# Output stage: the final norm gain after it is loaded, and tuning constants folded into the merge and w_out loading loop

A Trainium2 kernel in Tile, reviewed for correctness before it was run.

## The reference

~~~python
import math
import jax, jax.numpy as jnp
from jax import lax
import numpy as np
D_MODEL = 1024
BATCH = 1
SEQ = 1024
DEPTH = 1
ROPE_THETA = 10000.0
RMS_EPS = 1e-6
NEG_INF = -1e30
MLA_HEADS = 8
MLA_Q_RANK = 256
MLA_KV_RANK = 128
MLA_NOPE_DIM = 64
MLA_ROPE_DIM = 32
MLA_V_DIM = 64
MLA_QK_DIM = MLA_NOPE_DIM + MLA_ROPE_DIM
MLA_WIDTH = MLA_HEADS * MLA_V_DIM
Q_BLOCK = 128
DIL_CONFIGS = ((128, 1), (512, 4), (2048, 16))
DIL_GROUPS = len(DIL_CONFIGS)
DIL_HEADS_PER_GROUP = 8
DIL_HEAD_DIM = 64
DIL_HEADS = DIL_GROUPS * DIL_HEADS_PER_GROUP
DIL_QKV_WIDTH = DIL_HEADS * DIL_HEAD_DIM
DIL_WIDTH = DIL_HEADS_PER_GROUP * DIL_HEAD_DIM
IN_SPLITS = (MLA_Q_RANK, MLA_KV_RANK, MLA_ROPE_DIM, MLA_WIDTH,
             DIL_QKV_WIDTH, DIL_QKV_WIDTH, DIL_QKV_WIDTH, DIL_WIDTH,
             D_MODEL, D_MODEL)
IN_WIDTH = sum(IN_SPLITS)
kernel_name = "hybrid_mla_dilated_gated_encoder"
def rmsnorm(x, g):
    xf = x.astype(jnp.float32)
    xf = xf * lax.rsqrt(jnp.mean(xf * xf, axis=-1, keepdims=True) + RMS_EPS)
    return xf.astype(x.dtype) * g
def rope(t, positions):
    dim = t.shape[-1]
    inv_freq = ROPE_THETA ** (-jnp.arange(0, dim, 2, dtype=jnp.float32) / dim)
    ang = positions.astype(jnp.float32)[..., None] * inv_freq
    ang = jnp.concatenate([ang, ang], axis=-1)[:, :, None, :]
    cos, sin = jnp.cos(ang).astype(t.dtype), jnp.sin(ang).astype(t.dtype)
    t1, t2 = t[..., : dim // 2], t[..., dim // 2:]
    rot = jnp.concatenate([-t2, t1], axis=-1)
    return t * cos + rot * sin
def mla_attention(c_q, c_kv, k_rope, positions, q_norm_g, kv_norm_g, w_uq, w_ukv):
    B, S, _ = c_q.shape
    q = (rmsnorm(c_q, q_norm_g) @ w_uq).reshape(B, S, MLA_HEADS, MLA_QK_DIM)
    q = jnp.concatenate([q[..., :MLA_NOPE_DIM], rope(q[..., MLA_NOPE_DIM:], positions)], axis=-1)
    q = q * (MLA_QK_DIM ** -0.5)
    kv = (rmsnorm(c_kv, kv_norm_g) @ w_ukv).reshape(B, S, MLA_HEADS, MLA_NOPE_DIM + MLA_V_DIM)
    k_nope, v = kv[..., :MLA_NOPE_DIM], kv[..., MLA_NOPE_DIM:]
    k_pe = rope(k_rope[:, :, None, :], positions)
    k = jnp.concatenate([k_nope, jnp.broadcast_to(k_pe, (B, S, MLA_HEADS, MLA_ROPE_DIM))], axis=-1)
    n_blk = S // Q_BLOCK
    qb = q.reshape(B, n_blk, Q_BLOCK, MLA_HEADS, MLA_QK_DIM).transpose(1, 0, 2, 3, 4)
    def one_block(q_blk):
        s = jnp.einsum('bqhd,bkhd->bhqk', q_blk, k).astype(jnp.float32)
        p = jax.nn.softmax(s, axis=-1).astype(v.dtype)
        return jnp.einsum('bhqk,bkhd->bqhd', p, v)
    out = lax.map(one_block, qb)
    return out.transpose(1, 0, 2, 3, 4).reshape(B, S, MLA_WIDTH)
def dilated_group(q, k, v, dilation, side):
    B, S, H, D = q.shape
    L = S // dilation
    nb = -(-L // side)
    Lp = nb * side
    def to_sub(t):
        t = t.reshape(B, L, dilation, H, D).transpose(0, 2, 3, 1, 4)
        return jnp.pad(t, ((0, 0), (0, 0), (0, 0), (0, Lp - L), (0, 0)))
    def neighbourhood(t):
        tp = jnp.pad(t, ((0, 0), (0, 0), (0, 0), (side, side), (0, 0)))
        tb = tp.reshape(B, dilation, H, nb + 2, side, D)
        return jnp.concatenate([tb[:, :, :, :-2], tb[:, :, :, 1:-1], tb[:, :, :, 2:]], axis=4)
    qb = to_sub(q).reshape(B, dilation, H, nb, side, D)
    kb = neighbourhood(to_sub(k))
    vb = neighbourhood(to_sub(v))
    a = jnp.arange(side)[:, None]
    c = jnp.arange(3 * side)[None, :]
    key_pos = (jnp.arange(nb)[:, None, None] - 1) * side + c[None]
    valid = (c >= a)[None] & (c <= a + 2 * side)[None] & (key_pos >= 0) & (key_pos < L)
    s = jnp.einsum('brhnqd,brhnkd->brhnqk', qb, kb).astype(jnp.float32) * (D ** -0.5)
    s = jnp.where(valid, s, NEG_INF)
    m = jnp.max(s, axis=-1, keepdims=True)
    p = jnp.exp(s - m)
    den = jnp.sum(p, axis=-1)
    o = jnp.einsum('brhnqk,brhnkd->brhnqd', p.astype(v.dtype), vb).astype(jnp.float32) / den[..., None]
    lse = m[..., 0] + jnp.log(den)
    o = o.reshape(B, dilation, H, Lp, D)[:, :, :, :L].transpose(0, 3, 1, 2, 4).reshape(B, S, H, D)
    lse = lse.reshape(B, dilation, H, Lp)[:, :, :, :L].transpose(0, 3, 1, 2).reshape(B, S, H)
    return o, lse
def dilated_mixture(q, k, v, positions):
    B, S, _ = q.shape
    q = rope(q.reshape(B, S, DIL_HEADS, DIL_HEAD_DIM), positions)
    k = rope(k.reshape(B, S, DIL_HEADS, DIL_HEAD_DIM), positions)
    v = v.reshape(B, S, DIL_HEADS, DIL_HEAD_DIM)
    outs, lses = [], []
    for g, (window, dilation) in enumerate(DIL_CONFIGS):
        sl = slice(g * DIL_HEADS_PER_GROUP, (g + 1) * DIL_HEADS_PER_GROUP)
        o, lse = dilated_group(q[:, :, sl], k[:, :, sl], v[:, :, sl], dilation, window // (2 * dilation))
        outs.append(o)
        lses.append(lse)
    outs = jnp.stack(outs, axis=0)
    alpha = jax.nn.softmax(jnp.stack(lses, axis=0), axis=0)
    out = jnp.sum(alpha[..., None] * outs, axis=0)
    return out.reshape(B, S, DIL_WIDTH).astype(q.dtype)
def hybrid_layer(x, positions, attn_norm_g, w_in, b_gate, mla_q_norm_g, mla_kv_norm_g,
                 w_uq, w_ukv, w_o_mla, w_o_dil, w_out):
    h = rmsnorm(x, attn_norm_g)
    proj = h @ w_in
    split_points = [int(p) for p in np.cumsum(IN_SPLITS)[:-1]]
    (c_q, c_kv, k_rope, z_mla, q_dil, k_dil, v_dil, z_dil,
     g_mla, g_dil) = jnp.split(proj, split_points, axis=-1)
    a_out = mla_attention(c_q, c_kv, k_rope, positions, mla_q_norm_g, mla_kv_norm_g, w_uq, w_ukv)
    y_mla = (a_out * jax.nn.silu(z_mla)) @ w_o_mla
    d_out = dilated_mixture(q_dil, k_dil, v_dil, positions)
    y_dil = (d_out * jax.nn.silu(z_dil)) @ w_o_dil
    gate_mla = jax.nn.sigmoid(g_mla + b_gate[:D_MODEL])
    gate_dil = jax.nn.sigmoid(g_dil + b_gate[D_MODEL:])
    merged = gate_mla * y_mla + gate_dil * y_dil
    return x + merged @ w_out
def setup_inputs(seed: int = 0) -> dict:
    key = jax.random.key(seed)
    ks = jax.random.split(key, 14)
    f32 = jnp.float32
    def normal(k, shape, fan_in):
        return jax.random.normal(k, shape, f32) * fan_in ** -0.5
    def gain(k, shape):
        return 1.0 + 0.02 * jax.random.normal(k, shape, f32)
    x = jax.random.normal(ks[0], (BATCH, SEQ, D_MODEL), f32)
    positions = jnp.broadcast_to(jnp.arange(SEQ, dtype=jnp.int32)[None, :], (BATCH, SEQ))
    return {
        "x": x,
        "positions": positions,
        "attn_norm_g": gain(ks[1], (DEPTH, D_MODEL)),
        "w_in": normal(ks[2], (DEPTH, D_MODEL, IN_WIDTH), D_MODEL),
        "b_gate": 0.02 * jax.random.normal(ks[3], (DEPTH, 2 * D_MODEL), f32),
        "mla_q_norm_g": gain(ks[4], (DEPTH, MLA_Q_RANK)),
        "mla_kv_norm_g": gain(ks[5], (DEPTH, MLA_KV_RANK)),
        "w_uq": normal(ks[6], (DEPTH, MLA_Q_RANK, MLA_HEADS * MLA_QK_DIM), MLA_Q_RANK),
        "w_ukv": normal(ks[7], (DEPTH, MLA_KV_RANK, MLA_HEADS * (MLA_NOPE_DIM + MLA_V_DIM)), MLA_KV_RANK),
        "w_o_mla": normal(ks[8], (DEPTH, MLA_WIDTH, D_MODEL), MLA_WIDTH),
        "w_o_dil": normal(ks[9], (DEPTH, DIL_WIDTH, D_MODEL), DIL_WIDTH),
        "w_out": normal(ks[10], (DEPTH, D_MODEL, D_MODEL), D_MODEL),
        "final_norm_g": gain(ks[11], (D_MODEL,)),
    }
def reference(x, positions, attn_norm_g, w_in, b_gate, mla_q_norm_g, mla_kv_norm_g,
              w_uq, w_ukv, w_o_mla, w_o_dil, w_out, final_norm_g):
    h = x
    for layer in range(DEPTH):
        h = hybrid_layer(h, positions, attn_norm_g[layer], w_in[layer], b_gate[layer],
                         mla_q_norm_g[layer], mla_kv_norm_g[layer], w_uq[layer], w_ukv[layer],
                         w_o_mla[layer], w_o_dil[layer], w_out[layer])
    return rmsnorm(h, final_norm_g)
_drawn_inputs = setup_inputs
def setup_inputs(seed=0):
    import zlib
    import numpy as np
    out = dict(_drawn_inputs(seed))
    spreads = {}
    factors = {'attn_norm_g': 8.0,
     'b_gate': 21.74,
     'mla_q_norm_g': 8.0,
     'mla_kv_norm_g': 8.0,
     'final_norm_g': 8.012}
    for name, (base, spread) in spreads.items():
        noise = np.random.default_rng([zlib.crc32(name.encode()), seed]).standard_normal(out[name].shape)
        drawn = base * np.exp(spread * noise) if base else spread * noise
        out[name] = __import__('jax').numpy.asarray(drawn.astype(out[name].dtype))
    for name, factor in factors.items():
        out[name] = (out[name] * factor).astype(out[name].dtype)
    return out
~~~

## The kernel before

This version gave wrong values:

~~~text
output 0 (1, 1024, 1024): relative error 2.000e+00 (under 2e-2 is asked for); farthest at (0, 103, 865): -41.14009475708008 for 41.14002227783203
~~~

Parts that the change does not touch are left out, as marked.

~~~python
from contextlib import ExitStack
import numpy as np
import concourse.bacc as bacc
import concourse.bass as bass
import concourse.tile as tile
from concourse import mybir
from concourse.bass_utils import run_bass_kernel_spmd
F32 = mybir.dt.float32
F32R = mybir.dt.float32r
I32 = mybir.dt.int32
AF = mybir.ActivationFunctionType
ALU = mybir.AluOpType
AX = mybir.AxisListType
PSUM = bass.MemoryType.PSUM
DRAM = bass.MemoryType.DRAM
S = 1024
D = 1024
EPS = 1e-6
NEG = -8e30
MAGIC = 12582912.0
INV_2PI = 0.15915493667125702
C_2PI = (6.28125, 0.0019350051879882812, 3.019915981956753e-07, 2.5579538487363607e-12)
PI_LO = 3.1415925
QK_SCALE = float(np.float32(96.0 ** -0.5))
FIRST_FEED = 19
FEED = (1.9, 1.35, 1.2, 1.25, 2, 3, 1.1, 1.1)
BR_POOL = False
WO_STEP = 1
NG = 5
NB_BC = 4
NB_A = 6
NB_S, NB_PT, NB_PJ, NB_AV = 4, 2, 1, 1
DIL = (1, 4, 16)
T_ZM, T_QK = 0, 24
def run_all(gen):
    while True:
        try:
            next(gen)
        except StopIteration as e:
            return e.value
class Net:
    def __init__(self, tc, a):
        self.tc, self.nc, self.a = tc, tc.nc, a
        self.owed = 0.0
    def feed(self, n):
        self.owed += n
        while self.owed >= 1:
            self.owed -= 1
            with self.tc.issue_after(self.anchor.ins):
                next(self.fill, None)
    def dma(self, out, in_):
        out, in_ = (x.bitcast(F32) if x.dtype == F32R else x for x in (out, in_))
        self.nc.sync.dma_start(out=out, in_=in_)
    def mm3(self, out, lh, ll, rh, rl, start, stop):
        mm = self.nc.tensor.matmul
        mm(out, lh, rh, start=start, stop=False)
        mm(out, lh, rl, start=False, stop=False)
        return mm(out, ll, rh, start=False, stop=stop)
    def split(self, raw, h, l, sub):
        self.nc.scalar.copy(out=h, in_=raw)
        sub.tensor_tensor(out=l, in0=raw, in1=h.bitcast(F32), op=ALU.subtract)
    def wtile(self, src, wp=None, n=8):
        raw = self.wp.tile([128, 8, 128], F32, name="w_raw")
        wp = wp or self.wp
        h = wp.tile([128, 8, 128], F32R, name="w_h")
        l = wp.tile([128, 8, 128], F32R, name="w_l")
        self.dma(raw[:, :n], src)
        self.split(raw[:, :n], h[:, :n], l[:, :n], self.nc.gpsimd)
        return h, l
    def proj_half(self, w, half, pool):
        return run_all(self.proj_steps(w, half, pool))
    def proj_steps(self, w, half, pool):
        ps = pool.tile([128, 512], F32, name="pj")
# ... lines 74 to 79 left out
    def constants(self, cp):
        nc, a = self.nc, self.a
        t = cp.tile([128, 1], F32, name="warm")
        nc.vector.memset(t, 0.0)
        nc.scalar.activation(out=t, in_=t, func=AF.Square)
        c = cp.tile([128, 156], F32, name="consts")
        self.dma(c, a["consts"])
        self.ident, self.ga, self.gq, self.hb, self.iv = c[:, 0:128], c[:, 128:136], c[:, 136:139], c[:, 139:155], c[:64, 155:156]
    def rsqrt(self, x, scale, pool, n):
        v = self.nc.vector
        i = pool.tile([128, n], I32, name="rs_i")
        y, u = (pool.tile([128, n], F32, name=f"rs_{c}") for c in "yu")
        v.tensor_scalar(out=x, in0=x, scalar1=scale, scalar2=EPS, op0=ALU.mult, op1=ALU.add)
        v.tensor_scalar(out=i, in0=x.bitcast(I32), scalar1=1, scalar2=None, op0=ALU.arith_shift_right)
        v.tensor_scalar(out=y.bitcast(I32), in0=i, scalar1=-1.0, scalar2=float(0x5F3759DF), op0=ALU.mult, op1=ALU.add)
        for _ in range(3):
# ... lines 96 to 99 left out
    def rsqrt_half(self, x, pool):
        v = self.nc.vector
        y, u = (pool.tile([128, 1], F32, name=f"rs_{c}") for c in "yu")
# ... lines 103 to 107 left out
    def load_x(self, half, kc, xp):
        nc = self.nc
        c = slice(half * 512, half * 512 + 512)
        x = xp.tile([128, 512], F32, name="x_t", bufs=6)
# ... lines 112 to 115 left out
    def latent_proj(self, lp, wl, xp, pj):
        nc, a = self.nc, self.a
        v = nc.vector
        h = wl.tile([128, 8, 416], F32R, name="wl_h")
        l = wl.tile([128, 8, 416], F32R, name="wl_l")
        self.lat = lp.tile([128, 8, 448], F32, name="lat")
        self.lss = lp.tile([128, 2, 8], F32, name="lat_ss")
        nc.gpsimd.memset(self.lat[:, :, 384:448], 0.0)
        for half in range(2):
            ps = [pj.tile([128, 512], F32, name="pj") for _ in range(4)]
            todo = []
            for kc in range(8):
                self.load_x(half, kc, xp)
                if half == 0:
                    raw = wl.tile([128, 416], F32, name="wl_raw", bufs=3)
                    self.dma(raw, a["wl"][kc])
                    self.split(raw, h[:, kc], l[:, kc], nc.gpsimd if kc % 2 else v)
                for t in range(4):
                    todo.append((kc, t))
# ... lines 135 to 139 left out
            for t in range(4):
                i = 4 * half + t
                junk = xp.tile([128, 256], F32, name="x_junk", bufs=2)
# ... lines 143 to 146 left out
            if half == 0:
                v.tensor_scalar(out=self.hb, in0=self.hb, scalar1=0.5, scalar2=None, op0=ALU.mult)
    def token_factors(self, xp, pp):
        nc, a = self.nc, self.a
        ss = xp.tile([128, 8], F32, name="x_ss", bufs=1)
        for t in range(8):
            x = xp.tile([128, D], F32, name="x_in")
# ... lines 154 to 157 left out
        pt = pp.tile([128, 512], F32, name="pj")
        nc.tensor.transpose(pt[:8, :128], y, self.ident)
        row = xp.tile([8, 128], F32, name="x_row", bufs=1)
# ... lines 161 to 165 left out
    def tables(self, tp):
        nc, a = self.nc, self.a
        v = nc.vector
        pi = tp.tile([64, S], I32, name="pos_i", bufs=1)
        self.dma(pi, a["positions"].partition_broadcast(64))
        ang = tp.tile([64, S], F32, name="ang", bufs=1)
        v.tensor_copy(ang, pi)
        v.tensor_scalar(out=ang, in0=ang, scalar1=self.iv, scalar2=None, op0=ALU.mult)
        k = tp.tile([64, S], F32, name="pos_i", bufs=1)
        v.tensor_scalar(out=k, in0=ang, scalar1=INV_2PI, scalar2=MAGIC, op0=ALU.mult, op1=ALU.add)
        v.tensor_scalar(out=k, in0=k, scalar1=-MAGIC, scalar2=None, op0=ALU.add)
        for c in C_2PI:
            v.scalar_tensor_tensor(out=ang, in0=k, scalar=-float(np.float32(c)), in1=ang, op0=ALU.mult, op1=ALU.add)
        v.tensor_scalar(out=ang, in0=ang, scalar1=PI_LO, scalar2=-PI_LO, op0=ALU.min, op1=ALU.max)
        cs = tp.tile([64, 2, S], F32, name="cs", bufs=1)
        nc.scalar.activation(out=cs[:, 1], in_=ang, func=AF.Sin)
        v.scalar_tensor_tensor(out=ang, in0=ang, scalar=-1.0, in1=ang, op0=ALU.mult, op1=ALU.max)
        v.tensor_scalar(out=ang, in0=ang, scalar1=-1.0, scalar2=float(np.float32(np.pi / 2)), op0=ALU.mult, op1=ALU.add)
        nc.scalar.activation(out=cs[:, 0], in_=ang, func=AF.Sin)
        self.dma(self.cst, cs)
    def table(self, pool, name, first):
        t = pool.tile([128, 2, S], F32, name=name)
# ... lines 188 to 190 left out
    def rope(self, pa, pb, cos, sin, tp):
        nc = self.nc
        v = nc.vector
        m = [tp.tile([128, 512], F32, name=f"rope_m{i}") for i in range(4)]
        for mi, (p, tab) in zip(m, ((pa, cos), (pb, sin), (pb, cos), (pa, sin))):
            v.tensor_tensor(out=mi, in0=p, in1=tab, op=ALU.mult)
        nc.gpsimd.tensor_tensor(out=m[0], in0=m[0], in1=m[1], op=ALU.subtract)
        nc.gpsimd.tensor_tensor(out=m[2], in0=m[2], in1=m[3], op=ALU.add)
        return m[0], m[2]
    def up_weights(self, lp):
        nc, a = self.nc, self.a
        uh = lp.tile([128, 2, 768], F32R, name="uq_h")
        ul = lp.tile([128, 2, 768], F32R, name="uq_l")
        kh = lp.tile([128, 1024], F32R, name="ukv_h")
        kl = lp.tile([128, 1024], F32R, name="ukv_l")
        for i in range(3):
            raw = lp.tile([128, 1024], F32, name="u_raw")
            n = 768 if i < 2 else 1024
            self.dma(raw[:, :n], a["wuq"][:, 768 * i:768 * i + 768] if i < 2 else a["wukv"])
            self.split(raw[:, :n], uh[:, i] if i < 2 else kh, ul[:, i] if i < 2 else kl, nc.gpsimd)
        return uh, ul, kh, kl
    def latents(self, up, lp, tp, pj):
# ... lines 213 to 215 left out
        for half in range(2):
            c512 = slice(half * 512, half * 512 + 512)
            r = self.rcol[:, 4 * half:4 * half + 4]
            sc = tp.tile([128, 2, 4], F32, name="lat_sc")
# ... lines 220 to 225 left out
            for t in range(4):
                c = self.lat[:, 4 * half + t]
                for s, f in ((slice(0, 256), y[:, t:t + 1]), (slice(256, 384), y[:, 4 + t:5 + t]), (slice(384, 448), r[:, t:t + 1])):
                    v.tensor_scalar(out=c[:, s], in0=c[:, s], scalar1=f, scalar2=None, op0=ALU.mult)
            nh = lp.tile([128, 3, 512], F32R, name="lat_h", bufs=1)
            nl = lp.tile([128, 3, 512], F32R, name="lat_l", bufs=1)
            for i in range(4):
                w = 128 if i < 3 else 64
                pt = pj.tile([128, 512], F32, name="pj")
# ... lines 235 to 242 left out
            m = tp.tile([64, 512], F32, name="rope_m0")
            n = tp.tile([64, 512], F32, name="rope_m1")
# ... lines 245 to 249 left out
            st = tp.tile([128, 2, 512], F32R, name="mla_st")
            self.split(m, st[:64, 0], st[:64, 1], v)
            self.dma(self.kp[0:16, :, c512], st[0:16])
            self.dma(self.kp[16:32, :, c512], st[32:48])
            def up_q(cols):
                ps = pj.tile([128, 512], F32, name="pj")
# ... lines 256 to 258 left out
            def scaled(src, dst):
                st = tp.tile([128, 2, 512], F32R, name="mla_st")
# ... lines 261 to 269 left out
            for j in range(4):
                ps = pj.tile([128, 512], F32, name="pj")
                s = slice(128 * j, 128 * j + 128)
                self.mm3(ps, kh[:, s], kl[:, s], nh[:, 2], nl[:, 2], True, True)
                st = tp.tile([128, 2, 512], F32R, name="mla_st")
                self.split(ps, st[:, 0], st[:, 1], v)
                self.dma(self.kn[s, :, c512], st)
            for t in range(4):
                ps = pj.tile([128, 512], F32, name="pj")
                s = slice(128 * t, 128 * t + 128)
                self.mm3(ps, nh[:, 2, s], nl[:, 2, s], kh[:, 512:], kl[:, 512:], True, True)
                st = tp.tile([128, 2, 512], F32R, name="mla_st").rearrange("p a (h x) -> p (a h) x", x=128).rearrange("p h (a d) -> p h a d", a=2)
                pv = ps.rearrange("p (h d) -> p h d", d=64)
                self.split(pv, st[:, :, 0], st[:, :, 1], v)
                r0 = half * 512 + t * 128
                self.dma(self.mv[r0:r0 + 128], st.rearrange("p h a d -> p (h a d)"))
    def dil_v(self, g, quad, tp, pj):
        nc, a = self.nc, self.a
        w = []
        for kk in range(2):
            raw = self.wp.tile([128, 4, 256], F32, name="w_raw")
            wp = (self.wp, self.wpx)[kk]
            h = wp.tile([128, 4, 256], F32R, name="w_h")
            l = wp.tile([128, 4, 256], F32R, name="w_l")
            self.dma(raw, a["wv"][g * 2 + quad, kk])
            self.split(raw, h, l, nc.gpsimd)
            w.append((h, l))
        for t in range(8):
            ps = pj.tile([128, 512], F32, name="pj")[:, :256]
# ... lines 299 to 309 left out
            if g < 2:
                st = tp.tile([128, 4, 2, 64], F32R, name="dv_st")
# ... lines 312 to 315 left out
            else:
                st = tp.tile([128, 4, 64], F32, name="dv_s2")
                nc.scalar.mul(st, pv, f)
                self.dma(self.dv[2][128 * t:128 * t + 128, quad * 256:quad * 256 + 256], st.rearrange("p h d -> p (h d)"))
    def dil_qk(self, g, quad, which, tp, pj):
# ... lines 321 to 323 left out
        if g < 2:
            st = [[tp.tile([128, S], F32R, name=f"dq_st{c}{p}") for p in range(2)] for c in range(2)]
        else:
            st = [[tp.tile([128, S], F32, name=f"dq_st{c}0")] for c in range(2)]
        for half in range(2):
# ... lines 329 to 331 left out
            for c in range(2):
                if g == 0:
                    self.split(o[c], st[c][0][:, c512], st[c][1][:, c512], nc.gpsimd)
                    continue
                if g == 1:
                    src = o[c].rearrange("p (m r) -> p r m", r=4)
                    dst = [x.rearrange("p (r m) -> p r m", r=4)[:, :, 128 * half:128 * half + 128] for x in st[c]]
                    self.split(src, dst[0], dst[1], nc.gpsimd)
                else:
                    src = o[c].rearrange("p (m b e) -> p e b m", b=8, e=2)
# ... lines 342 to 350 left out
    def piece(self, src, j, half, zj, br, x, z):
# ... lines 352 to 354 left out
        self.nc.vector.tensor_tensor(out=x, in0=x, in1=z, op=ALU.mult)
        self.split(x, br[0][:, j, c], br[1][:, j, c], self.nc.gpsimd)
    def fillers(self, pj):
        nc, tc, a = self.nc, self.tc, self.a
        todo = [(j, half) for j in range(4) for half in range(2)]
        with tc.tile_pool(name="zt", bufs=2, side="right") as tp:
            z_tile = lambda: tp.tile([128, 512], F32, name="zg_z")
            t_tile = lambda: tp.tile([128, 512], F32, name="zg_t")
            for i in [4, 5, 6, 7, 0, 1, 2, 3, *range(16, 24), *range(8, 16)]:
                w = self.wtile(a["wt"][T_ZM + i])
                for half in range(2):
# ... lines 366 to 369 left out
                    if i < 8:
                        nc.scalar.activation(out=t, in_=z, func=AF.Tanh, scale=0.5)
                        nc.gpsimd.tensor_tensor(out=t, in0=t, in1=z, op=ALU.mult)
                        nc.gpsimd.tensor_tensor(out=t, in0=t, in1=z, op=ALU.add)
                        self.dma(self.zs[i][:, c], t)
                    else:
                        nc.scalar.activation(out=t, in_=z, func=AF.Tanh, scale=0.5, bias=self.hb[:, i - 8:i - 7])
                        self.dma(self.gt[i - 8][:, c], t)
                    if self.dil_done and todo:
                        j, h2 = todo.pop(0)
                        self.piece(self.da, j, h2, 4 + j, self.brd, z_tile(), t_tile())
                    yield
            while todo:
                while not self.dil_done:
                    yield
                j, h2 = todo.pop(0)
                self.piece(self.da, j, h2, 4 + j, self.brd, z_tile(), t_tile())
        self.ht_pool.close()
        right = lambda name, stack, bufs=1: stack.enter_context(tc.tile_pool(name=name, bufs=bufs, side="right"))
# ... lines 389 to 392 left out
        self.brm = [bp.tile([128, 4, S], F32R, name=f"brm_{c}") for c in "hl"]
        x_tile = lambda: self.ot.tile([128, 512], F32, name="br_x")
        t_tile = lambda: self.ot.tile([128, 512], F32, name="gate")
        todo = [(j, half) for j in range(3) for half in range(2)]
        for dt in range(8):
            if dt % 2 == 0:
                w = self.wtile(a["wod"][dt // 2])
            for half in range(2):
                c = slice(512 * half, 512 * half + 512)
                t, ps = yield from self.o_proj(1, dt, half, w, dt % 2 * 4, range(4), self.brd, t_tile(), pj)
                m1[dt, half] = self.m1_pool.tile([128, 512], F32, name=f"m1_{dt}{half}")
                nc.vector.scalar_tensor_tensor(out=m1[dt, half], in0=t, scalar=1.0, in1=ps, op0=ALU.add, op1=ALU.mult)
                if todo and todo[0][0] < self.mla_done:
                    j, h2 = todo.pop(0)
                    self.piece(self.ma, j, h2, j, self.brm, x_tile(), t_tile())
                yield
        while todo:
            while todo[0][0] >= self.mla_done:
                yield
            j, h2 = todo.pop(0)
            self.piece(self.ma, j, h2, j, self.brm, x_tile(), t_tile())
        for dt in range(8):
            if dt % 2 == 0:
                w = self.wtile(a["wom"][dt // 2], n=6)
            for half in range(2):
                c = slice(512 * half, 512 * half + 512)
                t, ps = yield from self.o_proj(0, dt, half, w, dt % 2 * 3, range(3), self.brm, t_tile(), pj)
                nc.vector.scalar_tensor_tensor(out=t, in0=t, scalar=1.0, in1=ps, op0=ALU.add, op1=ALU.mult)
                nc.gpsimd.tensor_tensor(out=m1[dt, half], in0=t, in1=m1[dt, half], op=ALU.add)
                self.early.append((half, dt))
                yield
                if self.stop:
                    return
    def o_proj(self, i, dt, half, w, w0, js, br, t, pp, w3=None):
        c = slice(512 * half, 512 * half + 512)
        ps = pp.tile([128, 512], F32, name="pj")
# ... lines 429 to 435 left out
    def mla_attention(self, ap, pp):
        nc = self.nc
        v = nc.vector
        for pair in range(4):
            num = ap.tile([128, S], F32, name="num", bufs=4)
            nm = ap.tile([128, 2, 8, 3], F32, name="m_nm", bufs=2)
            den = ap.tile([128, 2, 8, 2], F32, name="m_den", bufs=2)
            for hh in range(2):
                h = pair * 2 + hh
                q = self.op.tile([96, 2, S], F32R, name="op_a", bufs=2)
                k = self.op.tile([96, 2, S], F32R, name="op_b", bufs=2)
                vv = self.op.tile([128, 8, 128], F32R, name="op_c", bufs=2)
# ... lines 448 to 453 left out
                for u in range(4):
                    if u % 2 == 0:
                        av = pp.tile([128, 512], F32, name="av", bufs=NB_AV)
                    P = []
                    for b2 in range(2):
# ... lines 459 to 461 left out
                        for kb in range(2):
                            s = self.sp.tile([128, 512], F32, name="s_ps", bufs=NB_S)
# ... lines 464 to 469 left out
                        p = ap.tile([128, S], F32, name="p", bufs=3)
# ... lines 471 to 476 left out
                    for cp in range(4):
                        pt = pp.tile([128, 512], F32, name="pt", bufs=NB_PT)
# ... lines 479 to 484 left out
                        ph = ap.tile([128, 512], F32R, name="pt_h", bufs=2)
                        pl = ap.tile([128, 512], F32R, name="pt_l", bufs=2)
                        self.split(pt, ph, pl, v)
                        for c2 in range(2):
                            kc = cp * 2 + c2
                            s = slice(c2 * 256, c2 * 256 + 256)
                            nc.tensor.matmul(a_out, vv[:, kc], ph[:, s], start=kc == 0, stop=False)
                            nc.tensor.matmul(a_out, vv[:, kc], pl[:, s], start=False, stop=kc == 7)
                    if u % 2 == 1:
                        self.av_sum(av, num[64 * hh:64 * hh + 64, 256 * (u - 1):256 * (u - 1) + 512], ap)
                        if hh:
                            if pair == 3:
                                while self.brm is None:
                                    next(self.fill)
                            self.mla_finish(pair, u // 2, num, r, ap)
            self.mla_done = pair + 1
    def mla_factors(self, pair, half, den, ap, pp):
        nc = self.nc
        v = nc.vector
        d = ap.tile([128, 2, 4], F32, name="m_d", bufs=2)
        dv = den[:, :, 4 * half:4 * half + 4]
        v.tensor_tensor(out=d, in0=dv[:, :, :, 0], in1=dv[:, :, :, 1], op=ALU.add)
        v.tensor_scalar(out=d, in0=d, scalar1=2.0, scalar2=None, op0=ALU.mult)
        v.reciprocal(out=d, in_=d)
        tp = pp.tile([128, 512], F32, name="pt", bufs=NB_PT)
        nc.tensor.transpose(tp[:8, :128], d.rearrange("p h b -> p (h b)"), self.ident)
        ds = ap.tile([128, 512], F32, name="av_t", bufs=2)[:8, :128]
        nc.scalar.copy(out=ds, in_=tp[:8, :128])
        self.dma(self.mr[pair, half].rearrange("h (b t) -> (h b) t", t=128), ds)
        r = ap.tile([128, 512], F32, name="bc", bufs=NB_BC)
# ... lines 515 to 517 left out
    def mla_finish(self, pair, half, num, r, ap):
# ... lines 519 to 521 left out
        if pair < 3:
            nc.gpsimd.tensor_tensor(out=x, in0=x, in1=r, op=ALU.mult)
            self.dma(self.ma[pair][:, c], x)
            return
        z = ap.tile([128, 512], F32, name="bc", bufs=NB_BC)
        self.dma(z, self.zs[3][:, c])
        nc.gpsimd.tensor_tensor(out=z, in0=z, in1=r, op=ALU.mult)
        nc.vector.tensor_tensor(out=x, in0=x, in1=z, op=ALU.mult)
        self.split(x, self.brm[0][:, 3, c], self.brm[1][:, 3, c], nc.vector)
    def av_sum(self, av, out, ap, view=None):
        nc = self.nc
        t = ap.tile([128, 512], F32, name="av_t", bufs=2)[:64]
        nc.scalar.copy(out=t, in_=av[64:128])
        i0, i1 = av[0:64], t
        if view is not None:
            i0, i1 = view(i0), view(i1)
        nc.vector.tensor_tensor(out=out, in0=i0, in1=i1, op=ALU.add)
# ... lines 539 to 543 left out
    def dil_head(self, g, h, hh, st, num, ap, pp):
# ... lines 545 to 549 left out
        q = self.op.tile([128, 2, S], F32R, name="op_b", bufs=2)
        k = self.op.tile([128, S + 128], F32R, name="op_a", bufs=2)
        vv = self.op.tile([128, 9, 128], F32R, name="op_c", bufs=2)
# ... lines 553 to 557 left out
        for u in range(4):
            s = self.sp.tile([128, 512], F32, name="s_ps", bufs=NB_S)
            p = ap.tile([128, 512], F32, name="p", bufs=3)
            for i in range(2):
# ... lines 562 to 565 left out
                mask = self.mask0[:, 1 if b == 0 else 2 if b == 7 else 0] if g == 0 else self.mask1[:, i]
                mm(s[:, o], q[:, 0, qs], k[:, ks], start=True, stop=False)
                self.anchor = mm(s[:, o], q[0:64, 1, qs], k[0:64, ks], start=False, stop=True)
                self.soft_block(s[:, o], mask, p[:, o], st, g, hh, b)
            self.feed(FEED[2 * g])
            pt = pp.tile([128, 512], F32, name="pt", bufs=NB_PT)
# ... lines 572 to 575 left out
            if u % 2 == 0:
                av = pp.tile([128, 512], F32, name="av", bufs=NB_AV)
            if g == 0:
                z = u // 2 * 9
                t0 = 128 * (z + 1 + 4 * (u % 2))
                self.split(pt, self.pt0[0][:, t0:t0 + 512], self.pt0[1][:, t0:t0 + 512], nc.vector)
                if u % 2:
                    for c, (w, s0) in enumerate(((0, slice(z + 1, z + 10, 8)), (0, slice(z + 2, z + 4)), (1, slice(z + 4, z + 6)), (2, slice(z + 6, z + 8)), (2, slice(z, z + 9, 8)))):
# ... lines 584 to 586 left out
            else:
                a_out = av[:, 256 * (u % 2):256 * (u % 2) + 256]
                th = ap.tile([128, 512], F32R, name="pt_h", bufs=2)
                tl = ap.tile([128, 512], F32R, name="pt_l", bufs=2)
                self.split(pt, th, tl, nc.vector)
                for c in range(2):
                    for n, x in enumerate((th, tl)):
# ... lines 594 to 600 left out
    def dil_classes(self, pair, st, num, ap, pp):
# ... lines 602 to 604 left out
        k = self.op.tile([128, 2, 8, 64], F32, name="op_c", bufs=2)
        vz = self.op.tile([128, 16, 2, 64], F32, name="op_a", bufs=2)
        qz = []
        for hh in range(2):
            h = 2 * pair + hh
            q = self.op.tile([128, 8, 2, 64], F32, name="op_b", bufs=2)
            for e in range(2):
                r, c = slice(64 * e, 64 * e + 64), slice(512 * e, 512 * e + 512)
                nc.gpsimd.memset(q[r, :, 1 - e], 0.0)
                self.dma(q[r, :, e], self.dq[2][h, 0].rearrange("c r t -> (c r) t")[:, c].rearrange("r (b m) -> r b m", b=8))
                self.dma(k[r, hh], self.dk[2][h, 0].rearrange("c r t -> (c r) t")[:, c].rearrange("r (b m) -> r b m", b=8))
            qz.append(q)
            r, c = slice(64 * hh, 64 * hh + 64), slice(128 * pair + 64 * hh, 128 * pair + 64 * hh + 64)
            nc.gpsimd.memset(vz[r, :, 1 - hh], 0.0)
            self.dma(vz[r, :, hh], self.dv[2].rearrange("(j u) x -> j u x", u=16)[:, :, c])
        nm, den = (st[:, 2, i].rearrange("p h b -> p b h") for i in range(2))
        P = []
        for u in range(2):
            s = self.sp.tile([128, 512], F32, name="s_ps", bufs=NB_S)
# ... lines 624 to 629 left out
            p = ap.tile([128, 512], F32, name="p", bufs=3)
# ... lines 631 to 636 left out
        for u, p in enumerate(P):
            pt = pp.tile([128, 512], F32, name="pt", bufs=NB_PT)
# ... lines 639 to 642 left out
            ph = ap.tile([128, 512], F32, name="pt_h", bufs=2)
            nc.scalar.copy(out=ph, in_=pt)
            av = pp.tile([128, 512], F32, name="av", bufs=NB_AV)
# ... lines 646 to 649 left out
            v.tensor_copy(nv[:, 8 * u:8 * u + 8], av.rearrange("p (c j) -> p c j", c=8))
        v.tensor_scalar(out=st[:, 2, 0], in0=st[:, 2, 0], scalar1=0.125, scalar2=None, op0=ALU.mult)
    def dil_attention(self, ap, dx, pp):
        nc = self.nc
        v = nc.vector
        for pair in range(4):
            st = dx.tile([128, 3, 2, 2, 8], F32, name="d_st", bufs=2)
            nums = []
            for g in range(3):
                num = ap.tile([128, S], F32, name="num", bufs=4)
# ... lines 660 to 667 left out
    def combine(self, pair, st, nums, ap, dx, pp):
        nc = self.nc
        v = nc.vector
        tp = pp.tile([128, 512], F32, name="pt", bufs=NB_PT)
        nc.tensor.transpose(tp[:96, :128], st.rearrange("p g a h b -> p (g a h b)"), self.ident)
        ts = ap.tile([128, 512], F32, name="av_t", bufs=2)[:96, :128]
        nc.scalar.copy(out=ts, in_=tp[:96, :128])
        self.dma(self.sd[pair].rearrange("g a h (b t) -> (g a h b) t", t=128), ts)
        sn = dx.tile([16, 3, 4, 64], F32, name="c_sn", bufs=1)
# ... lines 677 to 685 left out
        w = dx.tile([16, 4, 2, 64], F32, name="c_w", bufs=1)
# ... lines 687 to 696 left out
        dd = dx.tile([16, 3, 2, 64], F32, name="c_d", bufs=1)
# ... lines 698 to 701 left out
        v.tensor_tensor(out=dd[:, 0], in0=dd[:, 0], in1=dd[:, 2], op=ALU.add)
        v.tensor_scalar(out=dd[:, 0], in0=dd[:, 0], scalar1=2.0, scalar2=None, op0=ALU.mult)
        v.reciprocal(out=dd[:, 0], in_=dd[:, 0])
        for g in range(3):
            v.tensor_tensor(out=w[:, g], in0=w[:, g], in1=dd[:, 0], op=ALU.mult)
        self.dma(self.rr[pair].rearrange("y (x t) -> x y t", t=64), w[:, 0:3].rearrange("p g h t -> p (g h) t"))
        for half in range(2):
            c = slice(512 * half, 512 * half + 512)
            for g in range(3):
                r = ap.tile([128, 512], F32, name="bc", bufs=NB_BC)
                for h in range(2):
                    self.dma(r[64 * h:64 * h + 64], self.rr[pair, 2 * g + h, c].partition_broadcast(64))
                v.tensor_tensor(out=nums[g][:, c], in0=nums[g][:, c], in1=r, op=ALU.mult)
            for g in (1, 2):
                nc.gpsimd.tensor_tensor(out=nums[0][:, c], in0=nums[0][:, c], in1=nums[g][:, c], op=ALU.add)
        self.dma(self.da[pair], nums[0])
    def output(self, pp):
        nc, a, tc = self.nc, self.a, self.tc
        v = nc.vector
        with tc.tile_pool(name="w3", bufs=1) as w3p, tc.tile_pool(name="wo", bufs=1) as wp, tc.tile_pool(name="mg", bufs=1) as mp:
            w3 = self.wtile(a["wom3"], wp=w3p)
            oh = wp.tile([128, 8, D], F32R, name="wout_h")
            ol = wp.tile([128, 8, D], F32R, name="wout_l")
            mh = {}
            ml = mp.tile([128, 8, S], F32R, name="mg_l")
            early = lambda half, dt: (half, dt) in self.early
            pairs = sorted({dt // 2 for half in range(2) for dt in range(8) if not early(half, dt)})
            order = [(half, 2 * p + i) for p in pairs[:-2] for half in range(2) for i in range(2) if not early(half, 2 * p + i)]
            for half in range(2):
                left = [dt for dt in range(8) if (half, dt) not in order]
                a1, a2 = ([dt for dt in left if early(half, dt) == e] for e in (False, True))
                order += [(half, x) for _, x in sorted([((i + .5) / len(y), x) for y in (a1, a2) for i, x in enumerate(y)])]
            done = [[dt for h, dt in order if h == half] for half in range(2)]
            w = {}
            loads = [(kc, slice(512 * ch, 512 * ch + 512)) for ch in range(2) for kc in range(8)]
            for half, dt in order:
                c = slice(512 * half, 512 * half + 512)
                t = mp.tile([128, 512], F32, name="gate", bufs=NG)
                if not early(half, dt):
                    if dt // 2 not in w:
                        w[dt // 2] = self.wtile(a["wom"][dt // 2], n=6)
                    t, ps = run_all(self.o_proj(0, dt, half, w[dt // 2], dt % 2 * 3, range(4), self.brm, t, pp, w3))
                else:
                    t, ps = run_all(self.o_proj(0, dt, half, None, 0, [3], self.brm, t, pp, w3))
                v.scalar_tensor_tensor(out=t, in0=t, scalar=1.0, in1=ps, op0=ALU.add, op1=ALU.mult)
                nc.gpsimd.tensor_tensor(out=t, in0=t, in1=self.m1[dt, half], op=ALU.add)
                mh[dt, half] = self.m1_pool.tile([128, 512], F32R, name=f"m1_{dt}{half}")
                self.split(t, mh[dt, half], ml[:, dt, c], v)
                for _ in range(WO_STEP):
                    if loads:
                        kc, cs = loads.pop(0)
                        raw = mp.tile([128, 512], F32, name="wo_raw", bufs=3)
                        self.dma(raw, a["w_out"][128 * kc:128 * kc + 128, cs])
                        self.split(raw, oh[:, kc, cs], ol[:, kc, cs], v)
            self.brm_pool.close()
            with tc.tile_pool(name="fin", bufs=2) as tp:
                gf = tp.tile([128, D], F32, name="g_fin", bufs=1)
                self.dma(gf, a["g_final"].partition_broadcast(128))
                for t in range(8):
                    ts = slice(128 * t, 128 * t + 128)
                    x = tp.tile([128, D], F32, name="x_res")
                    self.dma(x, a["x"][ts, :])
                    y = tp.tile([128, D], F32, name="y_out")
                    ss = tp.tile([128, 3], F32, name="o_ss")
                    cuts = (0, 512, 768, 1024) if t == 7 else (0, 512, 1024)
                    for i, (lo, hi) in enumerate(zip(cuts, cuts[1:])):
                        cs = slice(lo, hi)
                        ps = pp.tile([128, 512], F32, name="pj")[:, :hi - lo]
                        for n, kc in enumerate(done[t // 4]):
                            self.mm3(ps, mh[kc, t // 4][:, 128 * (t % 4):128 * (t % 4) + 128], ml[:, kc, ts], oh[:, kc, cs], ol[:, kc, cs], n == 0, n == 7)
                        v.scalar_tensor_tensor(out=x[:, cs], in0=ps, scalar=0.5, in1=x[:, cs], op0=ALU.mult, op1=ALU.add)
                        nc.scalar.activation(out=y[:, cs], in_=x[:, cs], func=AF.Square, accum_out=ss[:, i:i + 1])
                        nc.gpsimd.tensor_tensor(out=x[:, cs], in0=x[:, cs], in1=gf[:, cs], op=ALU.mult)
                        if i == 0:
                            v.tensor_scalar(out=ss[:, 0:1], in0=ss[:, 0:1], scalar1=0.5 / D, scalar2=0.5 * EPS, op0=ALU.mult, op1=ALU.add)
                        else:
                            v.scalar_tensor_tensor(out=ss[:, i:i + 1], in0=ss[:, i:i + 1], scalar=0.5 / D, in1=ss[:, i - 1:i], op0=ALU.mult, op1=ALU.add)
                    rs = self.rsqrt_half(ss[:, i:i + 1], tp)
                    nc.scalar.mul(y[:, 0:512], x[:, 0:512], rs)
                    v.tensor_scalar(out=y[:, 512:D], in0=x[:, 512:D], scalar1=rs, scalar2=None, op0=ALU.mult)
                    self.dma(a["out"][ts, 512:D], y[:, 512:D])
                    self.dma(a["out"][ts, 0:512], y[:, 0:512])
    def run(self):
        tc, nc = self.tc, self.nc
        with ExitStack() as ctx:
            dp = ctx.enter_context(tc.tile_pool(name="dram", bufs=1, space=DRAM))
            dt = lambda name, shape, d=F32: dp.tile(list(shape), d, name=name)
# ... lines 789 to 797 left out
            cp = ctx.enter_context(tc.tile_pool(name="const", bufs=1))
            self.constants(cp)
            self.rs, self.cst = dt("s_rs", (8, 128)), dt("s_cs", (64, 2, S))
            self.rcol = cp.tile([128, 8], F32, name="rcol")
            self.rcol4 = cp.tile([128, 4, 2], F32, name="rcol4")
# ... lines 803 to 805 left out
            self.wp = ctx.enter_context(tc.tile_pool(name="wp", bufs=2, side="right"))
            hp = self.ht_pool.enter_context(tc.tile_pool(name="ht", bufs=1, side="right"))
            self.R = hp.tile([128, S], F32, name="R")
            self.hTh = hp.tile([128, 8, S], F32R, name="hT_h")
            self.hTl = hp.tile([128, 8, S], F32R, name="hT_l")
            with tc.tile_pool(name="wpx", bufs=2, side="right") as self.wpx, tc.tile_pool(name="cosd", bufs=1, side="right") as dpool:
                z = dpool.tile([128, 8, 64], F32, name="zero")
                with tc.tile_pool(name="pj_a", bufs=NB_A, space=PSUM) as pj:
                    with tc.tile_pool(name="dvp", bufs=3) as vp, tc.tile_pool(name="lp", bufs=1) as lp, \
                            tc.tile_pool(name="pj_l", bufs=8 - NB_A, space=PSUM) as pl:
                        with tc.tile_pool(name="wl", bufs=1) as wl, tc.tile_pool(name="xp", bufs=3) as xp:
# ... lines 817 to 819 left out
                        with tc.tile_pool(name="cosm", bufs=1) as mpool, tc.tile_pool(name="up", bufs=1) as lp:
# ... lines 821 to 823 left out
                            with tc.tile_pool(name="lt", bufs=2) as tp:
# ... lines 825 to 832 left out
                    with tc.tile_pool(name="dt", bufs=2, side="right") as tp:
                        for x in (self.cos_d, self.sin_d):
                            for half in range(2):
                                c = slice(512 * half, 512 * half + 512)
                                nc.gpsimd.tensor_tensor(out=x[:, c], in0=x[:, c], in1=self.R[:, c], op=ALU.mult)
                        for quad in range(2):
                            for g in range(3):
# ... lines 840 to 842 left out
            pp = ctx.enter_context(tc.tile_pool(name="at", bufs=1, space=PSUM))
            self.sp = at.enter_context(tc.tile_pool(name="at_s", bufs=1, space=PSUM))
            pj = at.enter_context(tc.tile_pool(name="pj_b", bufs=NB_PJ, space=PSUM))
            self.dil_done, self.mla_done, self.brm, self.early, self.stop = False, 0, None, [], False
            self.fill = self.fillers(pj)
            for _ in range(FIRST_FEED):
                next(self.fill)
            with tc.tile_pool(name="op", bufs=1) as self.op, tc.tile_pool(name="ap", bufs=1) as ap:
                with tc.tile_pool(name="dx", bufs=1) as dx:
                    m = dx.tile([128, 1280], F32, name="masks")
# ... lines 853 to 855 left out
                    self.pt0 = [dx.tile([128, 19 * 128], F32R, name=f"pt0_{c}") for c in "hl"]
                    for x in self.pt0:
                        nc.gpsimd.memset(x.bitcast(F32).rearrange("p (s q) -> p s q", q=128)[:, 0:19:9], 0.0)
                    self.dil_attention(ap, dx, pp)
                with tc.tile_pool(name="brd", bufs=1) as bp:
                    self.brd = [bp.tile([128, 4, S], F32R, name=f"brd_{c}") for c in "hl"]
# ... lines 862 to 867 left out
            with tc.tile_pool(name="yo", bufs=5, space=PSUM) as py:
                self.output(py)
            self.end_pools.close()
def _layout(inputs):
# ... lines 872 to 890 left out
    i16 = np.float32(10000.0) ** (-ar(0, 32, 2, dtype=np.float32) / np.float32(32))
    q, c = ar(128)[:, None], ar(256)[None, :]
    band = (c >= q) & (c <= q + 128)
    m0 = np.stack([band, band & (c >= 64), band & (c < 192)], 1)
# ... lines 895 to 903 left out
    return {
# ... lines 905 to 914 left out
        "wod": f(wo[1].reshape(4, 128, 8, 128)),
        "w_out": f(np.asarray(inputs["w_out"])[0]),
        "g_final": f(np.asarray(inputs["final_norm_g"])),
        "consts": consts,
        "masks": f(np.concatenate([mask(m).reshape(128, -1) for m in (m0, m1)], 1)),
    }
def program(arrays):
    nc = bacc.Bacc("TRN2", target_bir_lowering=False, num_devices=1, dynamic_dma_scratch_size=1024)
    a = {n: nc.dram_tensor(n, list(x.shape), mybir.dt.from_np(x.dtype), kind="ExternalInput").ap() for n, x in arrays.items()}
    a["out"] = nc.dram_tensor("out", [S, D], F32, kind="ExternalOutput").ap()
# ... lines 925 to 932 left out
~~~

## The change

The change finishes the output stage of the kernel. The final RMS-norm gain `gf` is multiplied by -1 once after its broadcast load, so that it cancels the sign that the short reciprocal square root `rsqrt_half` leaves in its result. The tuning constants `BR_POOL`, `WO_STEP` and `NG` are removed. The merge loop now loads and splits exactly one piece of `w_out` per merged tile and keeps five `gate` buffers.

~~~diff
--- before.py
+++ after.py
@@ -23,11 +23,8 @@
 PI_LO = 3.1415925
 QK_SCALE = float(np.float32(96.0 ** -0.5))
 FIRST_FEED = 19
 FEED = (1.9, 1.35, 1.2, 1.25, 2, 3, 1.1, 1.1)
-BR_POOL = False
-WO_STEP = 1
-NG = 5
 NB_BC = 4
 NB_A = 6
 NB_S, NB_PT, NB_PJ, NB_AV = 4, 2, 1, 1
 DIL = (1, 4, 16)
@@ -735,9 +732,9 @@
             w = {}
             loads = [(kc, slice(512 * ch, 512 * ch + 512)) for ch in range(2) for kc in range(8)]
             for half, dt in order:
                 c = slice(512 * half, 512 * half + 512)
-                t = mp.tile([128, 512], F32, name="gate", bufs=NG)
+                t = mp.tile([128, 512], F32, name="gate", bufs=5)
                 if not early(half, dt):
                     if dt // 2 not in w:
                         w[dt // 2] = self.wtile(a["wom"][dt // 2], n=6)
                     t, ps = run_all(self.o_proj(0, dt, half, w[dt // 2], dt % 2 * 3, range(4), self.brm, t, pp, w3))
@@ -746,18 +743,17 @@
                 v.scalar_tensor_tensor(out=t, in0=t, scalar=1.0, in1=ps, op0=ALU.add, op1=ALU.mult)
                 nc.gpsimd.tensor_tensor(out=t, in0=t, in1=self.m1[dt, half], op=ALU.add)
                 mh[dt, half] = self.m1_pool.tile([128, 512], F32R, name=f"m1_{dt}{half}")
                 self.split(t, mh[dt, half], ml[:, dt, c], v)
-                for _ in range(WO_STEP):
-                    if loads:
-                        kc, cs = loads.pop(0)
-                        raw = mp.tile([128, 512], F32, name="wo_raw", bufs=3)
-                        self.dma(raw, a["w_out"][128 * kc:128 * kc + 128, cs])
-                        self.split(raw, oh[:, kc, cs], ol[:, kc, cs], v)
+                kc, cs = loads.pop(0)
+                raw = mp.tile([128, 512], F32, name="wo_raw", bufs=3)
+                self.dma(raw, a["w_out"][128 * kc:128 * kc + 128, cs])
+                self.split(raw, oh[:, kc, cs], ol[:, kc, cs], v)
             self.brm_pool.close()
             with tc.tile_pool(name="fin", bufs=2) as tp:
                 gf = tp.tile([128, D], F32, name="g_fin", bufs=1)
                 self.dma(gf, a["g_final"].partition_broadcast(128))
+                nc.gpsimd.tensor_scalar(out=gf, in0=gf, scalar1=-1.0, scalar2=None, op0=ALU.mult)
                 for t in range(8):
                     ts = slice(128 * t, 128 * t + 128)
                     x = tp.tile([128, D], F32, name="x_res")
                     self.dma(x, a["x"][ts, :])
~~~

## The check

The check is the build for the chip, then a run in the instruction-level simulator with its race detector on. The run must end, and the outputs must be finite and agree with the reference within bounds. The ways it can end:

A. it passes
B. a data race: two accesses to the same memory (SBUF, PSUM or DRAM) that nothing orders, a PSUM bank conflict among them
C. a semaphore race: a wait that different increments can meet, or an increment or clear that is not ordered with a wait and can change what the wait sees
D. deadlock or hang: instructions wait on each other for ever, whether the build finds the cycle, the simulator stops, or the run times out
E. NaN or inf turns up in an output or on the way
F. wrong values: finite, but they differ from the reference by more than the check allows
G. a read of memory that was never written or still holds another tile's data, or an access out of bounds
H. the build refuses the kernel: no space, an operand or instruction that the hardware rules do not allow, or a check of the builder such as low-precision accumulation
I. the chip stops the program with an error

## The review, before the run

The earlier version built, ran to the end with the race detector on, and returned -41.140095 for 41.140022 with a relative error of 2.000. That is the reference with its sign reversed, right to about 2e-6 at the worst element. The questions are whether one negation corrects every element, and whether the edit adds a new hazard.

**Sign.** Every output element passes through `nc.gpsimd.tensor_tensor(out=x[:, cs], in0=x[:, cs], in1=gf[:, cs], op=ALU.mult)`. The cuts (0, 512, 1024), or (0, 512, 768, 1024) for `t == 7`, cover all 1024 columns once. The scaling by `rs` then takes columns 0:512 on the Scalar engine and 512:D on the Vector engine, both from that product. Negating `gf` therefore flips each output exactly once.

The sum of squares is taken by `AF.Square` from `x` before the gain is applied, so the norm is unchanged. Multiplying by -1.0 is exact in fp32, so no accuracy is lost. The body of `rsqrt_half` is not shown. A negative result from it fits a Newton step written as (u - 1.5)·y and run an odd number of times, and it fits the measured error.

**Order on `gf`.** The broadcast DMA writes it, the new GpSimd `tensor_scalar` reads and writes it in place, and the GpSimd multiplies read it. All name the same tile, so the framework orders DMA to negate (RAW) and negate to multiply (RAW). The in-place access patterns are identical, and each Q7 core touches only its own 16 partitions. The negation stands outside the `for t in range(8)` loop, so it runs once. `gf` has `bufs=1` under a name of its own and is never reallocated. Safe.

**Legality of the new instruction.** It is fp32, SBUF to SBUF, with one immediate and `scalar2=None`, the form used elsewhere on the Vector engine. `gf` is not in PSUM, which the Trainium skill's "GPSIMD Engine Reference" says GpSimd cannot reach. Its 1024-column row fits the existing tile, so no space is added.

**Loop count of `loads.pop(0)`.** The `if loads` guard is gone, so the count must match. `loads` has 2 × 8 = 16 entries. `order` takes some (half, dt) pairs first, then for each half `left = [dt for dt in range(8) if (half, dt) not in order]`, split into the early and the not early. Each of the 16 pairs appears once, whatever `self.early` holds, including when `pairs` has fewer than three members. There are sixteen pops from sixteen entries, so no IndexError, and all of `oh` and `ol` is written before the final matmuls. With `WO_STEP = 1` the earlier loop issued the same sequence.

**Names.** The inner `kc, cs` do not overwrite `c`, which `ml[:, dt, c]` uses. `bufs=5` equals the old `NG`. `WO_STEP` and `NG` have no other use in the visible code. `BR_POOL` has no visible use at all; a use in a left-out line would be a NameError at build, but the diff edits no such line.

**Slots and deadlock.** `gate` (5) and `wo_raw` (3) rotate as before. The new instruction waits only for the `gf` DMA, which may wait for the space released by `self.brm_pool.close()`. Those releases depend on merge-stage work that precedes it, and nothing in that work depends on `gf`. There is no cycle.

**PSUM and matmuls.** The `yo` pool, the `mm3` start and stop flags, and the eight entries of `done[t // 4]` per half are unchanged. Safe.

**Numerics elsewhere.** A printed 2.000 alone would allow a small residual beside the sign flip. The farthest element agreeing in magnitude to 2e-6 makes a residual near 2e-2 unlikely.

The place that deserves the least trust is the removal of `BR_POOL`, because the left-out lines cannot be searched. Next is the assumption that the sign flip was uniform over all rows.

Chances: A 0.93, B 0.005, C 0.005, D 0.01, E 0.005, F 0.02, G 0.005, H 0.015, I 0.005.

Forecast: A

## The result

The version passed the check.

## Why

The earlier run decides most of this. That version built, ran to the end, and returned -41.14009475708008 for 41.14002227783203 with relative error 2.000e+00. The magnitudes differ by about 7.2e-5, or 1.8e-6 of the value, so the farthest element was the right number with the wrong sign. The loop edit repeats what `WO_STEP = 1` and `NG = 5` already did, so the negation of `gf` is the one change that alters a value.

**Each output flips once.** `nc.gpsimd.tensor_tensor(out=x[:, cs], in0=x[:, cs], in1=gf[:, cs], op=ALU.mult)` runs over cuts that cover columns 0 to 1024 once, for every `t`. Both final scalings, by `nc.scalar.mul` and by `v.tensor_scalar`, read that product. The `AF.Square` line reads `x` before the gain, so the norm is untouched. Multiplying by -1.0 is exact.

Placed at the top of the `for t in range(8)` body, the negation would have flipped `gf` again on every trip. Trips 0, 2, 4 and 6 would come out right, and 1, 3, 5 and 7 negated.

**Order on `gf`.** The DMA writes the whole tile, the GpSimd `tensor_scalar` reads and rewrites the same tile, and the multiplies read it. Tile derives both read-after-write dependencies from these accesses. The tile has `bufs=1` and is allocated once, so its slot is not handed to another tile while the loop runs. Issued before `self.dma(gf, ...)`, the negation would have read a tile that nothing had written.

**Sixteen pops from sixteen entries.** `loads` holds 2 × 8 = 16 pieces. `order` contains each of the 16 `(half, dt)` pairs once: the first comprehension takes some, and `left` takes those `not in order`, split into early and not early. The unguarded `loads.pop(0)` therefore never meets an empty list and leaves nothing over. A seventeenth pair would have raised IndexError during the build. A missing pair would have left a piece of `oh` and `ol` unwritten for the final matmuls to read.

**Buffers.** `gate` keeps five slots and `wo_raw` three, as before. The new instruction's only data dependency is the load of `gf`, and no merge-stage instruction uses `gf`, so it closes no cycle. `BR_POOL` is gone without harm, since the run reached the end with no line needing it.

**What is not settled.** The arithmetic of `rsqrt_half` is among the lines left out, so the source of the minus sign rests on the description of the change and on the earlier result, not on code shown. The earlier printout named one element and a rounded 2.000. By itself it did not exclude a smaller error elsewhere; the pass does, to within the bound. The loop cleanup alone and the negation alone were not run.

## On a chip

Nothing shown says that the simulator reproduces the chip's own activation tables: the Trainium skill's "ScalarE: Activation LUTs" describes functions as piecewise cubics with a per-function error budget, and this kernel uses `AF.Sin` and `AF.Tanh`, so the margin on silicon is not shown. Nothing shown gives a run time on a chip or a run there.

## The review in hindsight

The review was right. The deciding step was to read the earlier error as the reference with its sign reversed, and then to follow `gf` through every column cut to show that one negation reaches each output exactly once and leaves the sum of squares alone. The count of 16 entries against 16 pairs closed the removed guard.

One argument was weaker than it looked. The new instruction was called legal in part because its form is "used elsewhere on the Vector engine". The visible GpSimd calls are `tensor_tensor` and `memset` plus nothing of this kind, so a Vector precedent does not show that the builder accepts `tensor_scalar` on GpSimd. The pass supplies that. The account of `rsqrt_half` as an odd number of (u - 1.5)·y steps was offered as something that fits, with the code not shown, and it remains a guess.

## What to carry to other kernels

When a run is wrong by a relative error of 2.000 and the printed element agrees in magnitude, look for a lost sign. Then check that the correction reaches every output exactly once, outside any loop that would apply it again and after any use that must not see it. When a guard such as `if loads` is removed, count the entries against the trips for every way the trip list can be formed. A legal form on one engine is not proof for another; look for a call on the same engine.
